# GLA stage: dividing the evacuation of the turned key rows between two engines, and letting TensorE enter the stage before Pool has finished the gate products

A Trainium2 kernel in raw Bass, reviewed for correctness before it was run.

## The reference

~~~python
import math
import jax, jax.numpy as jnp
from jax import lax
import numpy as np
D_MODEL = 1024
BATCH = 1
SEQ = 128
DEPTH = 2
DEC_BATCH = 1
DEC_SEQ = 512
PAST_LEN = 128
GRID_W = 64
HEAD_DIM = 64
GQA_HEADS = 8
GQA_KV_HEADS = 2
GQA_GROUP = GQA_HEADS // GQA_KV_HEADS
GLA_HEADS = 4
GLA_DK = 64
GLA_DV = 128
GLA_RANK = 16
GLA_TAU = 16.0
GLA_CHUNK = 64
DIFF_HEADS = 4
DIFF_DV = 2 * HEAD_DIM
N_BRANCH = 3
BRANCH_W = 512
FFN_HIDDEN = ((8 * D_MODEL + 3 * 256 - 1) // (3 * 256)) * 256
ROPE_THETA = 10000.0
Q_BLOCK = 128
EPS = 1e-6
SPLIT_SIZES = (
    GQA_HEADS * HEAD_DIM, GQA_KV_HEADS * HEAD_DIM, GQA_KV_HEADS * HEAD_DIM,
    GLA_HEADS * GLA_DK, GLA_HEADS * GLA_DK, GLA_HEADS * GLA_DV, 2 * GLA_RANK, GLA_HEADS * GLA_DV,
    DIFF_HEADS * 2 * HEAD_DIM, DIFF_HEADS * 2 * HEAD_DIM, DIFF_HEADS * DIFF_DV,
    N_BRANCH * D_MODEL,
)
N_IN = sum(SPLIT_SIZES)
kernel_name = 'hybrid_diffusion_gqa_gla_diffattn_step'
def rms_norm(x, g):
    x32 = x.astype(jnp.float32)
    y = x32 * lax.rsqrt(jnp.mean(x32 * x32, axis=-1, keepdims=True) + EPS)
    return (y * g.astype(jnp.float32)).astype(x.dtype)
def split_columns(z):
    points, acc = [], 0
    for s in SPLIT_SIZES[:-1]:
        acc += s
        points.append(acc)
    return jnp.split(z, points, axis=-1)
def axial_rope_angles(n_tokens):
    n_rows = n_tokens // GRID_W
    row = jnp.repeat(jnp.arange(n_rows, dtype=jnp.float32), GRID_W)
    col = jnp.tile(jnp.arange(GRID_W, dtype=jnp.float32), n_rows)
    n_freq = HEAD_DIM // 4
    freqs = ROPE_THETA ** (-jnp.arange(n_freq, dtype=jnp.float32) / n_freq)
    return row[:, None] * freqs, col[:, None] * freqs
def rope_half(x, ang):
    ang = ang.reshape((1, ang.shape[0]) + (1,) * (x.ndim - 3) + (ang.shape[-1],))
    cos, sin = jnp.cos(ang), jnp.sin(ang)
    x1, x2 = jnp.split(x, 2, axis=-1)
    return jnp.concatenate([x1 * cos - x2 * sin, x2 * cos + x1 * sin], axis=-1)
def apply_axial_rope(x, angles):
    ang_row, ang_col = angles
    x32 = x.astype(jnp.float32)
    half = HEAD_DIM // 2
    out = jnp.concatenate([rope_half(x32[..., :half], ang_row), rope_half(x32[..., half:], ang_col)], axis=-1)
    return out.astype(x.dtype)
def sweep_query_blocks(fn, q):
    b, n = q.shape[:2]
    nb = n // Q_BLOCK
    blocks = jnp.moveaxis(q.reshape((b, nb, Q_BLOCK) + q.shape[2:]), 1, 0)
    out = lax.map(fn, blocks)
    return jnp.moveaxis(out, 0, 1).reshape((b, n) + out.shape[3:])
def gqa_block(q, k, v):
    s = jnp.einsum('bqkgd,bskd->bkgqs', q, k).astype(jnp.float32) * (HEAD_DIM ** -0.5)
    p = jax.nn.softmax(s, axis=-1).astype(v.dtype)
    return jnp.einsum('bkgqs,bskd->bqkgd', p, v)
def diff_block(q, k, v, lam):
    s = jnp.einsum('bqhmd,bshmd->bhmqs', q, k).astype(jnp.float32) * (HEAD_DIM ** -0.5)
    p = jax.nn.softmax(s, axis=-1)
    p = p[:, :, 0] - lam * p[:, :, 1]
    return jnp.einsum('bhqs,bshe->bqhe', p.astype(v.dtype), v)
def gla_chunked(q, k, v, log_a, s0):
    b, n, h, dk = q.shape
    dv = v.shape[-1]
    nc = n // GLA_CHUNK
    f32 = jnp.float32
    q = q.astype(f32).reshape(b, nc, GLA_CHUNK, h, dk)
    k = k.astype(f32).reshape(b, nc, GLA_CHUNK, h, dk)
    v = v.astype(f32).reshape(b, nc, GLA_CHUNK, h, dv)
    cum = jnp.cumsum(log_a.astype(f32).reshape(b, nc, GLA_CHUNK, h, dk), axis=2)
    last = cum[:, :, -1]
    q_dec = q * jnp.exp(cum)
    k_inv = k * jnp.exp(-cum)
    k_to_end = k * jnp.exp(last[:, :, None] - cum)
    mask = jnp.tril(jnp.ones((GLA_CHUNK, GLA_CHUNK), dtype=bool))
    a = jnp.where(mask, jnp.einsum('bcihd,bcjhd->bchij', q_dec, k_inv), 0.0)
    o_intra = jnp.einsum('bchij,bcjhe->bcihe', a, v)
    ds = jnp.einsum('bcjhd,bcjhe->bchde', k_to_end, v)
    def step(s, inp):
        decay, d = inp
        return decay[..., None] * s + d, s
    s_final, s_prev = lax.scan(step, s0.astype(f32), (jnp.moveaxis(jnp.exp(last), 1, 0), jnp.moveaxis(ds, 1, 0)))
    s_prev = jnp.moveaxis(s_prev, 0, 1)
    o_inter = jnp.einsum('bcihd,bchde->bcihe', q_dec, s_prev)
    return (o_intra + o_inter).reshape(b, n, h, dv), s_final
def gla_bidirectional(q, k, v, log_a, s0):
    o_f, s_f = gla_chunked(q, k, v, log_a[:, :, 0], s0[:, 0])
    flip = lambda t: jnp.flip(t, axis=1)
    o_b, s_b = gla_chunked(flip(q), flip(k), flip(v), flip(log_a[:, :, 1]), s0[:, 1])
    return o_f + flip(o_b), jnp.stack([s_f, s_b], axis=1)
def token_mixers(h, p, l, angles, ctx):
    b, n = h.shape[:2]
    (gq, gk, gv, lq, lk, lv, lr, lgo, dq, dk, dv, merge) = split_columns(h @ p['w_in'][l])
    gq = rms_norm(gq.reshape(b, n, GQA_HEADS, HEAD_DIM), p['gqa_q_norm'][l])
    gk = rms_norm(gk.reshape(b, n, GQA_KV_HEADS, HEAD_DIM), p['gqa_k_norm'][l])
    gv = gv.reshape(b, n, GQA_KV_HEADS, HEAD_DIM)
    dq = rms_norm(dq.reshape(b, n, DIFF_HEADS, 2, HEAD_DIM), p['diff_q_norm'][l])
    dk = rms_norm(dk.reshape(b, n, DIFF_HEADS, 2, HEAD_DIM), p['diff_k_norm'][l])
    dv = dv.reshape(b, n, DIFF_HEADS, DIFF_DV)
    if angles is not None:
        gq, gk = apply_axial_rope(gq, angles), apply_axial_rope(gk, angles)
        dq, dk = apply_axial_rope(dq, angles), apply_axial_rope(dk, angles)
    if ctx is None:
        gk_all, gv_all, dk_all, dv_all = gk, gv, dk, dv
        s0 = jnp.zeros((b, 2, GLA_HEADS, GLA_DK, GLA_DV), jnp.float32)
    else:
        c_gk, c_gv, c_state, c_dk, c_dv = ctx
        gk_all = jnp.concatenate([gk, c_gk.astype(gk.dtype)], axis=1)
        gv_all = jnp.concatenate([gv, c_gv.astype(gv.dtype)], axis=1)
        dk_all = jnp.concatenate([dk, c_dk.astype(dk.dtype)], axis=1)
        dv_all = jnp.concatenate([dv, c_dv.astype(dv.dtype)], axis=1)
        s0 = c_state
    gqa_out = sweep_query_blocks(lambda qb: gqa_block(qb, gk_all, gv_all),
                                 gq.reshape(b, n, GQA_KV_HEADS, GQA_GROUP, HEAD_DIM)).reshape(b, n, BRANCH_W)
    lq = lq.reshape(b, n, GLA_HEADS, GLA_DK) * (GLA_DK ** -0.5)
    lk = lk.reshape(b, n, GLA_HEADS, GLA_DK)
    lv = lv.reshape(b, n, GLA_HEADS, GLA_DV)
    z = jnp.einsum('bnzr,zrf->bnzf', lr.reshape(b, n, 2, GLA_RANK), p['gla_alpha_up'][l]) + p['gla_alpha_bias'][l]
    log_a = (jax.nn.log_sigmoid(z.astype(jnp.float32)) / GLA_TAU).reshape(b, n, 2, GLA_HEADS, GLA_DK)
    o_gla, s_new = gla_bidirectional(lq, lk, lv, log_a, s0)
    gla_out = rms_norm(o_gla.astype(h.dtype), p['gla_out_norm'][l]) * jax.nn.silu(lgo.reshape(b, n, GLA_HEADS, GLA_DV))
    gla_out = gla_out.reshape(b, n, BRANCH_W)
    lam_init = 0.8 - 0.6 * math.exp(-0.3 * l)
    lp = p['diff_lambda'][l].astype(jnp.float32)
    lam = jnp.exp(jnp.sum(lp[0] * lp[1])) - jnp.exp(jnp.sum(lp[2] * lp[3])) + lam_init
    d_out = sweep_query_blocks(lambda qb: diff_block(qb, dk_all, dv_all, lam), dq)
    diff_out = (rms_norm(d_out, p['diff_sub_norm'][l]) * (1.0 - lam_init)).reshape(b, n, BRANCH_W)
    outs = jnp.stack([gqa_out, gla_out, diff_out], axis=2)
    y = jnp.einsum('bnie,ied->bnid', outs, p['w_branch'][l])
    gates = jax.nn.sigmoid(merge.reshape(b, n, N_BRANCH, D_MODEL))
    mixed = jnp.sum(gates * y, axis=2) @ p['w_out'][l]
    return mixed, (gk, gv, s_new.astype(h.dtype), dk, dv)
def layer(x, cond, p, l, angles, ctx):
    mod = jax.nn.silu(cond) @ p['w_mod'][l] + p['b_mod'][l]
    sh1, sc1, g1, sh2, sc2, g2 = jnp.split(mod, 6, axis=-1)
    h = rms_norm(x, p['norm1'][l]) * (1.0 + sc1) + sh1
    mixed, ctx_out = token_mixers(h, p, l, angles, ctx)
    x = x + g1 * mixed
    h = rms_norm(x, p['norm2'][l]) * (1.0 + sc2) + sh2
    a, u = jnp.split(h @ p['w_ffn_in'][l], 2, axis=-1)
    x = x + g2 * ((jax.nn.silu(a) * u) @ p['w_ffn_out'][l])
    return x, ctx_out
def setup_inputs(seed: int = 0) -> dict:
    key = jax.random.key(seed)
    ks = jax.random.split(key, 32)
    nrm = lambda k, shape, s=1.0: jax.random.normal(k, shape, jnp.float32) * s
    gain = lambda k, shape: 1.0 + 0.02 * jax.random.normal(k, shape, jnp.float32)
    return {
        'x_prompt': nrm(ks[0], (BATCH, SEQ, D_MODEL)),
        'x_sample': nrm(ks[1], (DEC_BATCH, DEC_SEQ, D_MODEL)),
        'c': nrm(ks[2], (DEC_BATCH, D_MODEL)),
        'cache_gqa_k': nrm(ks[3], (DEC_BATCH, DEPTH, PAST_LEN, GQA_KV_HEADS, HEAD_DIM)),
        'cache_gqa_v': nrm(ks[4], (DEC_BATCH, DEPTH, PAST_LEN, GQA_KV_HEADS, HEAD_DIM)),
        'state_gla': nrm(ks[5], (DEC_BATCH, DEPTH, 2, GLA_HEADS, GLA_DK, GLA_DV)),
        'cache_diff_k': nrm(ks[6], (DEC_BATCH, DEPTH, PAST_LEN, DIFF_HEADS, 2, HEAD_DIM)),
        'cache_diff_v': nrm(ks[7], (DEC_BATCH, DEPTH, PAST_LEN, DIFF_HEADS, DIFF_DV)),
        'c_ctx': nrm(ks[8], (D_MODEL,)),
        'w_mod': nrm(ks[9], (DEPTH, D_MODEL, 6 * D_MODEL), 0.5 * D_MODEL ** -0.5),
        'b_mod': nrm(ks[10], (DEPTH, 6 * D_MODEL), 0.01),
        'norm1': gain(ks[11], (DEPTH, D_MODEL)),
        'norm2': gain(ks[12], (DEPTH, D_MODEL)),
        'w_in': nrm(ks[13], (DEPTH, D_MODEL, N_IN), D_MODEL ** -0.5),
        'gqa_q_norm': gain(ks[14], (DEPTH, HEAD_DIM)),
        'gqa_k_norm': gain(ks[15], (DEPTH, HEAD_DIM)),
        'gla_alpha_up': nrm(ks[16], (DEPTH, 2, GLA_RANK, GLA_HEADS * GLA_DK), GLA_RANK ** -0.5),
        'gla_alpha_bias': nrm(ks[17], (DEPTH, 2, GLA_HEADS * GLA_DK), 0.1),
        'gla_out_norm': gain(ks[18], (DEPTH, GLA_DV)),
        'diff_q_norm': gain(ks[19], (DEPTH, HEAD_DIM)),
        'diff_k_norm': gain(ks[20], (DEPTH, HEAD_DIM)),
        'diff_lambda': nrm(ks[21], (DEPTH, 4, HEAD_DIM), 0.1),
        'diff_sub_norm': gain(ks[22], (DEPTH, DIFF_DV)),
        'w_branch': nrm(ks[23], (DEPTH, N_BRANCH, BRANCH_W, D_MODEL), BRANCH_W ** -0.5),
        'w_out': nrm(ks[24], (DEPTH, D_MODEL, D_MODEL), D_MODEL ** -0.5),
        'w_ffn_in': nrm(ks[25], (DEPTH, D_MODEL, 2 * FFN_HIDDEN), D_MODEL ** -0.5),
        'w_ffn_out': nrm(ks[26], (DEPTH, FFN_HIDDEN, D_MODEL), FFN_HIDDEN ** -0.5),
    }
def reference(x_prompt, x_sample, c, cache_gqa_k, cache_gqa_v, state_gla, cache_diff_k, cache_diff_v,
              c_ctx, w_mod, b_mod, norm1, norm2, w_in, gqa_q_norm, gqa_k_norm, gla_alpha_up, gla_alpha_bias,
              gla_out_norm, diff_q_norm, diff_k_norm, diff_lambda, diff_sub_norm, w_branch, w_out,
              w_ffn_in, w_ffn_out):
    p = {
        'w_mod': w_mod, 'b_mod': b_mod, 'norm1': norm1, 'norm2': norm2, 'w_in': w_in,
        'gqa_q_norm': gqa_q_norm, 'gqa_k_norm': gqa_k_norm, 'gla_alpha_up': gla_alpha_up,
        'gla_alpha_bias': gla_alpha_bias, 'gla_out_norm': gla_out_norm, 'diff_q_norm': diff_q_norm,
        'diff_k_norm': diff_k_norm, 'diff_lambda': diff_lambda, 'diff_sub_norm': diff_sub_norm,
        'w_branch': w_branch, 'w_out': w_out, 'w_ffn_in': w_ffn_in, 'w_ffn_out': w_ffn_out,
    }
    y_prompt = x_prompt
    cond_ctx = c_ctx[None, None, :]
    ctx_tensors = []
    for l in range(DEPTH):
        y_prompt, ctx_t = layer(y_prompt, cond_ctx, p, l, None, None)
        ctx_tensors.append(ctx_t)
    new_gqa_k = jnp.stack([t[0] for t in ctx_tensors], axis=1)
    new_gqa_v = jnp.stack([t[1] for t in ctx_tensors], axis=1)
    new_state_gla = jnp.stack([t[2] for t in ctx_tensors], axis=1)
    new_diff_k = jnp.stack([t[3] for t in ctx_tensors], axis=1)
    new_diff_v = jnp.stack([t[4] for t in ctx_tensors], axis=1)
    angles = axial_rope_angles(x_sample.shape[1])
    y_sample = x_sample
    cond_lat = c[:, None, :]
    for l in range(DEPTH):
        ctx = (cache_gqa_k[:, l], cache_gqa_v[:, l], state_gla[:, l], cache_diff_k[:, l], cache_diff_v[:, l])
        y_sample, _ = layer(y_sample, cond_lat, p, l, angles, ctx)
    return (y_prompt, y_sample, new_gqa_k, new_gqa_v, new_state_gla, new_diff_k, new_diff_v)
_drawn_inputs = setup_inputs
def setup_inputs(seed=0):
    import zlib
    import numpy as np
    out = dict(_drawn_inputs(seed))
    spreads = {}
    factors = {'cache_gqa_k': 8.0,
     'cache_gqa_v': 7.8,
     'state_gla': 8.0,
     'norm2': 6.828,
     'gqa_q_norm': 8.0,
     'gqa_k_norm': 7.666,
     'gla_out_norm': 22.955,
     'diff_q_norm': 8.0,
     'diff_k_norm': 2.916,
     'diff_lambda': 3.588,
     'diff_sub_norm': 30.863,
     'cache_diff_k': 8.0,
     'cache_diff_v': 8.0}
    for name, (base, spread) in spreads.items():
        noise = np.random.default_rng([zlib.crc32(name.encode()), seed]).standard_normal(out[name].shape)
        drawn = base * np.exp(spread * noise) if base else spread * noise
        out[name] = __import__('jax').numpy.asarray(drawn.astype(out[name].dtype))
    for name, factor in factors.items():
        out[name] = (out[name] * factor).astype(out[name].dtype)
    return out
~~~

## The kernel before

This version passed the check below.

Parts that the change does not touch are left out, as marked.

~~~python
import math
from contextlib import ExitStack, contextmanager
import numpy as np
import concourse.bass as bass
from concourse import mybir
F32 = mybir.dt.float32
F32R = mybir.dt.float32r
I32 = mybir.dt.int32
ACT = mybir.ActivationFunctionType
ALU = mybir.AluOpType
AX = mybir.AxisListType
ds = bass.ds
P = 128
D = 1024
KT = D // P
DEPTH = 2
SEQ, DEC, PAST = 128, 512, 128
TT = (SEQ + DEC) // P
CTX = TT - 1
HALF = 320
TILE_AT = [0, 128, 384, 512, 256]
POS = [0, 1, 3, 4, 2]
T = 2 * HALF
HD = 64
BW = 512
RANK = 16
TAU = 16.0
CH = 64
NCH = T // CH
FF = 2816
FT = FF // P
EPS = 1e-6
SLAB = 2048
BLK = 512
W256 = 256
MG = 32
C_GQ, C_GK, C_GV, C_LQ, C_LK, C_LV, C_LR, C_LGO, C_DQ, C_DK, C_DV, C_MG = (
    0, 512, 640, 768, 1024, 1280, 1792, 1824, 2336, 2848, 3360, 3872)
K_ID, K_ONE, K_LAM = 0, 128, 258
K_COLS = 264
G_MF, G_MB, G_CM, G_COLS = 0, 128, 256, 256 + T
RING = 10
ROW_BANK = [0, 1, 2, 3, 4, 5, 6, 7, 0, 1]
ROW_BACK = [2, 2, 10, 10, 10, 10, 10, 10, 8, 8]
# ... lines 45 to 75 left out
SOFTWARE_DMA = ("small_params",)
class Stages:
    def __init__(self, nc, ctx):
        self.nc, self.ctx, self.sem_sets, self.turn, self.sems = nc, ctx, ([], []), 0, {}
        self.whole, self.last_matmul, self.stage, self.early, self.open = None, None, 0, (), ()
        self.near = {engine: ctx.enter_context(nc.semaphore(f"near_{engine}")) for engine in ("pool", "act")}
        self.nears = {"pool": 0, "act": 0}
        self.ended = {engine: ctx.enter_context(nc.semaphore(f"ended_{engine}")) for engine in ("sp", "pool", "act", "dve")}
# ... lines 84 to 134 left out
        self.g_s = [at(f"g_s{u}", [P, NCH, P], 5120 * u) for u in range(4)]
        self.g_ker = at("g_ker", [P, 4, TT, P], x0 + 51200)
        self.g_am = at("g_am", [P, 2, 2, 2, P], x1 + 10240)
        self.g_au = at("g_au", [32, 2, 256], x1 + 14336)
# ... lines 139 to 195 left out
        self.ps = ctx.enter_context(nc.psum_tensor("ps", [P, 8, 512], F32))
    def at(self, name, shape, offset, dt=F32):
        return self.nc.alloc_sbuf_tensor_at(name, shape, dt, offset=16512 + offset)
    def sem(self, name):
        if name not in self.sems:
            pool, used = self.sem_sets[self.turn], len(self.sems) - sum(n in SOFTWARE_DMA for n in self.sems)
            if name in SOFTWARE_DMA:
                self.sems[name] = self.ctx.enter_context(self.nc.semaphore(name))
                return self.sems[name]
            if len(pool) == used:
                pool.append(self.ctx.enter_context(self.nc.semaphore(f"set{self.turn}_{used}")))
# ... lines 207 to 209 left out
    def block(self):
        yield self.whole
        if self.last_matmul is not None:
            self.border()
    def border(self):
        self.stage += 1
        k, ended = self.stage, self.ended
        matmuls, count, early = self.sem(self.last_matmul[0]), self.last_matmul[1], self.early
        used = [s.num for s in self.sems.values()]
        @self.whole.sync
# ... lines 220 to 241 left out
        def _(pe):
            for engine in ("pool", "dve", "act"):
                if engine not in early:
                    pe.wait_ge(ended[engine], k)
                elif engine in self.near:
                    pe.wait_ge(self.near[engine], self.nears[engine])
        self.sems, self.last_matmul, self.turn, self.early, self.open = {}, None, 1 - self.turn, (), early
    def near_end(self, eng, name):
        eng.sem_inc(self.near[name], 1)
        self.nears[name] += 1
# ... lines 252 to 380 left out
UNITS = [(hp, dr) for hp in range(2) for dr in range(2)]
# ... lines 382 to 420 left out
def gate_exps(nc, m, act, u):
# ... lines 422 to 425 left out
    if u == 3:
        act.wait_ge(m.sem("unit_done"), 3 * 1 + 3)
    nc.scalar.activation(eq, b[:, :], ACT.Exp, scale=1.0 / TAU).then_inc(m.sem("gate_exp"), 1)
    nc.scalar.activation(ek, b[:, :], ACT.Exp, scale=-1.0 / TAU).then_inc(m.sem("gate_exp"), 1)
# ... lines 430 to 444 left out
def gate_scale(nc, m, pool, u):
    hp, dr = UNITS[u]
    qd, ki, ke, eq, ek = unit_buffers(m, u)
    done = m.sem("unit_done")
    if dr == 1:
        pool.wait_ge(done, 3 * u)
    pool.wait_ge(m.sem("gate_exp"), 4 * u + 4)
    nc.gpsimd.tensor_tensor(ke, m.lT[:, 2 + hp, :], ke, ALU.mult).then_inc(done, 1)
    nc.gpsimd.tensor_tensor(qd, m.lT[:, hp, :], eq, ALU.mult).then_inc(done, 1)
    if dr == 1:
        pool.wait_ge(done, 3 * u + 1)
    nc.gpsimd.tensor_tensor(ki, m.lT[:, 2 + hp, :], ek, ALU.mult).then_inc(done, 1)
def attention_slabs():
    WIDE = 512
    return [(C_GQ, WIDE, 0), (C_GQ, WIDE, 1), (C_DQ, WIDE, 0), (C_DQ, WIDE, 1), (C_GK, W256, 1),
            (C_DK, WIDE, 0), (C_DK, WIDE, 1), (C_DV, WIDE, 0), (C_DV, WIDE, 1)]
def raw_slot(s):
    return (s + 1) % 2
def load_attention_slab(sp, m, d, L, s, sem):
    c0, cols, part = attention_slabs()[s]
    load_w_rows(sp, m, d, L, c0, cols, part, raw_slot(s), sem)
def spill_x(sp, m, d):
    sp.dma_start(d["x_spill"], flat(m.xT[:, :, :])).then_inc(m.sem("x_spilled"), 16)
def gla(nc, m, d, L, ahead):
    run = [list(range(0, 7)) + [8, 9], list(range(7, 0, -1)) + [9, 8]]
    blank = [8, 9]
    def ds_at(idx, rows=slice(0, P)):
        tt, half = idx // 2, idx % 2
        return m.ps[rows, 2, half * P:(half + 1) * P] if tt == CTX else m.ps[rows, half, tt * P:(tt + 1) * P]
    m.last_matmul, m.early = ("q_half_done", 10), ("act",)
    with m.block() as block:
        @block.sync
        def _(sp):
            def store(u):
                hp, dr = UNITS[u]
                sp.wait_ge(m.sem("state_done"), u + 1)
                sp.dma_start(d["new_state_gla"][0, ds(L, 1), dr, 2 * hp:2 * hp + 2, :, :].
                             rearrange("a h k e -> (a h k) e"), m.g_s[u][:, blank[dr], :]
                             ).then_inc(m.sem("state_out"), 16)
            for s in range(ahead):
                sp.sem_inc(m.sem(f"slab_loaded{s}"), 16)
            for s in range(ahead, 2):
                load_attention_slab(sp, m, d, L, s, m.sem(f"slab_loaded{s}"))
            for u, (hp, dr) in enumerate(UNITS):
                sp.dma_start(m.g_s[u][:, (0, 7)[dr], :],
                             d["state_gla"][0, ds(L, 1), dr, 2 * hp:2 * hp + 2, :, :].
                             rearrange("a h k e -> (a h k) e")).then_inc(m.sem(f"state_in{u}"), 16)
            for s in (2, 3):
                sp.wait_ge(m.sem("slab_low"), s - 1)
                load_attention_slab(sp, m, d, L, s, m.sem(f"slab_loaded{s}"))
            sp.wait_ge(m.sem("ds_done"), 4)
            sp.dma_start(m.r_tab[:, :, :, :], d["const_rope"]).then_inc(m.sem("rope_tables"), 16)
            for u in range(4):
                store(u)
            sp.wait_ge(m.sem("slab_loaded3"), 16)
            sp.wait_ge(m.sem("state_out"), 64)
        @block.gpsimd
        def _(pool):
            lg = m.lg[:, :, :].rearrange("p t (h c) -> p (t h) c", c=P)
            pool.wait_ge(m.sem("slab_low"), 2)
            nc.gpsimd.tensor_tensor(lg, lg, m.g_on[:, :].unsqueeze(1).broadcast_to([P, 20, P]), ALU.mult
                                    ).then_inc(m.sem("lg_gained"), 1)
            pool.wait_ge(m.sem("ds_done"), 4)
            pool.wait_ge(m.sem("rope_tables"), 16)
            for kind in range(4):
                w = m.gains[:, L, kind, :].unsqueeze(1).broadcast_to([P, TT, HD])
                nc.gpsimd.tensor_tensor(m.r_c[:, kind, :, :], m.r_tab[:, 0, :, :], w, ALU.mult).then_inc(m.sem("tables"), 1)
                nc.gpsimd.tensor_tensor(m.r_s[:, kind, :, :], m.r_tab[:, 1, :, :], w, ALU.mult).then_inc(m.sem("tables"), 1)
            pool.wait_ge(m.sem("tables"), 8)
        @block.scalar
        def _(act):
            def ker_rows(u):
                act.wait_ge(m.sem("ke_turned"), u + 1)
                nc.scalar.activation(m.g_ker[:, u, :, :].rearrange("p t c -> p (t c)"),
                                     m.ps[:, 2 * u:2 * u + 2, :].rearrange("p b c -> p (b c)")[:, 0:T], ACT.Copy
                                     ).then_inc(m.sem("ke_rows"), 1)
            def slab_high(s):
                act.wait_ge(m.sem(f"slab_loaded{s}"), 16)
                if s >= 2:
                    act.wait_ge(m.sem("q_half_done"), 8)
                nc.scalar.activation(m.wH[:, s % 2, :], m.raw[:, raw_slot(s), :], ACT.Copy).then_inc(m.sem("slab_high"), 1)
            def q_rows(tt):
                act.wait_ge(m.sem("q_half_done"), 2 * tt + 2 if tt < 3 else 6 + tt)
                nc.scalar.activation(m.rq[:, 0:4, tt, :], m.ps[:, 1 if tt == 4 else 3, :].rearrange("p (b c) -> p b c", c=P), ACT.Copy
                                     ).then_inc(m.sem("q_copied"), 1)
            def squares(hp, tt):
                act.wait_ge(m.sem("o_summed"), 5 * hp + tt + 1)
                for hh in range(2):
                    g, n = 10 * hp + 2 * tt + hh, 10 * hp + 2 * tt + hh
                    if n >= 2:
                        act.wait_ge(m.sem("o_squared"), n - 1)
                    nc.scalar.activation(m.g_sq[:, hh, :], m.glr[:, tt, (2 * hp + hh) * P:(2 * hp + hh + 1) * P], ACT.Square,
                                         accum_out=m.g_st[:, g:g + 1]).then_inc(m.sem("o_squared"), 1)
            def std(hp):
                half = slice(10 * hp, 10 * hp + 10)
                act.wait_ge(m.sem("o_squared"), 10 * hp + 10)
                nc.scalar.activation(m.g_st[:, 20:40][:, half], m.g_st[:, half], ACT.Sqrt, scale=1.0 / P,
                                     bias=m.cst[:, K_LAM + 4:K_LAM + 5]).then_inc(m.sem("o_std"), 1)
            slab_high(0)
            ker_rows(0)
            ker_rows(1)
            ker_rows(2)
            ker_rows(3)
            slab_high(1)
            q_rows(0)
            for a in range(2 * TT):
                if a in (1, 3):
                    q_rows((a + 1) // 2)
                squares(a // TT, a % TT)
                if a % TT == TT - 1:
                    std(a // TT)
            slab_high(2)
            m.near_end(act, "act")
            q_rows(3)
            q_rows(4)
        @block.tensor
        def _(pe):
            for u in range(4):
                if u == 2 + L:
                    m.all_ended(pe)
                for tt in range(TT):
                    last = nc.tensor.transpose(m.ps[:, 2 * u + tt // 4, (tt % 4) * P:(tt % 4 + 1) * P],
                                               tok(unit_buffers(m, u)[2], tt), m.cst[:, K_ID:K_ID + P])
                last.then_inc(m.sem("ke_turned"), 1)
            def state_steps(u):
                hp, _ = UNITS[u]
                pe.wait_ge(m.sem("ke_rows"), max(2, u + 1))
                if u:
                    pe.wait_ge(m.sem("state_done"), u)
                for idx in [8, 0, 1, 2, 3, 4, 5, 6, 7, 9]:
                    tt, half = idx // 2, idx % 2
                    if idx == 9:
                        pe.wait_ge(m.sem("ds_first"), u + 1)
                    for hh in range(2):
                        last = nc.tensor.matmul(ds_at(idx, slice(64 * hh, 64 * hh + 64)),
                                                m.g_ker[64 * half:64 * half + 64, u, tt, 64 * hh:64 * hh + 64],
                                                m.lv[64 * half:64 * half + 64, tt, (2 * hp + hh) * P:(2 * hp + hh + 1) * P],
                                                start=True, stop=True)
                    if idx == 8:
                        last.then_inc(m.sem("ds_first"), 1)
                last.then_inc(m.sem("ds_done"), 1)
            def scores(a):
                hp, tt = a // TT, a % TT
                pe.wait_ge(m.sem("ke_rows"), 4)
                if a >= 1:
                    pe.wait_ge(m.sem("a_masked"), a)
                for dr in range(2):
                    qd, ki, *_ = unit_buffers(m, 2 * hp + dr)
                    for hh in range(2):
                        h = slice(64 * hh, 64 * hh + 64)
                        last = nc.tensor.matmul(m.ps[:, 6 + hh, dr * P:(dr + 1) * P], tok(ki[h, :], tt), tok(qd[h, :], tt),
                                                start=True, stop=True)
                last.then_inc(m.sem("a_done"), 1)
            def outputs(a):
                hp, tt = a // TT, a % TT
                pe.wait_ge(m.sem("a_masked"), a + 1)
                pe.wait_ge(m.sem("state_done"), 2 * hp + 2)
                if a >= 1:
                    pe.wait_ge(m.sem("o_summed"), a)
                for hh in range(2):
                    for dr in range(2):
                        nc.tensor.matmul(m.ps[:, 4 + hh, 0:P], m.g_am[:, a % 2, hh, dr, :],
                                         m.lv[:, tt, (2 * hp + hh) * P:(2 * hp + hh + 1) * P],
                                         start=(dr == 0), stop=False, skip_group_check=True)
                for dr in range(2):
                    qd = unit_buffers(m, 2 * hp + dr)[0]
                    for turn in range(2):
                        for hh in range(2):
                            half = (hh + turn) % 2
                            idx = 2 * tt + half
                            if idx == blank[dr]:
                                continue
                            q = chunk_pos(idx) * CH
                            last = nc.tensor.matmul(m.ps[64 * half:64 * half + 64, 4 + hh, 0:P],
                                                    qd[64 * hh:64 * hh + 64, q:q + CH],
                                                    m.g_s[2 * hp + dr][64 * hh:64 * hh + 64, idx, :],
                                                    start=False, stop=(dr == 1), skip_group_check=True)
                last.then_inc(m.sem("o_done"), 1)
            def q_half(tt, part):
                if tt == 0:
                    pe.wait_ge(m.sem("slab_low"), part + 1)
                if part == 0:
                    if tt == 0:
                        pe.wait_ge(m.sem("ke_rows"), 2)
                    elif tt == 4:
                        pe.wait_ge(m.sem("state_done"), 4)
                    else:
                        pe.wait_ge(m.sem("q_copied"), tt)
                wh, wl = (w[:, part, :].rearrange("p (k c) -> p k c", c=512) for w in (m.wH, m.wL))
                row_part(nc, m, wh, wl, tt, 1 if tt == 4 else 3, 512, part).then_inc(m.sem("q_half_done"), 1)
            state_steps(0)
            scores(0)
            q_half(0, 0)
            state_steps(1)
            q_half(0, 1)
            for a in range(2 * TT):
                if a + 1 < 2 * TT:
                    scores(a + 1)
                if a < 4:
                    q_half(1 + a // 2, a % 2)
                elif a == 6:
                    q_half(3, 0)
                outputs(a)
                if a == 0:
                    state_steps(2)
                elif a == 2:
                    state_steps(3)
            q_half(4, 0)
            q_half(3, 1)
            q_half(4, 1)
        @block.vector
        def _(dve):
# ... lines 657 to 680 left out
                    dve.wait_ge(m.sem("o_done"), a - 1)
                msk = m.g_cst[:, G_MF:G_MF + 2 * P].bitcast(I32)
                nc.vector.copy_predicated(m.g_am[:, a % 2, :, :, :].rearrange("p h r c -> p h (r c)"),
                                          msk.unsqueeze(1).broadcast_to([P, 2, 2 * P]), m.ps[:, 6:8, 0:2 * P]
                                          ).then_inc(m.sem("a_masked"), 1)
            def out(a):
                hp, tt = a // TT, a % TT
                dve.wait_ge(m.sem("o_done"), a + 1)
                nc.vector.tensor_copy(m.glr[:, tt, hp * 256:(hp + 1) * 256].rearrange("p (h c) -> p h c", h=2),
                                      m.ps[:, 4:6, 0:P]).then_inc(m.sem("o_summed"), 1)
            def slab_low(s):
                dve.wait_ge(m.sem("slab_high"), s + 1)
                nc.vector.tensor_tensor(m.wL[:, s % 2, :], m.raw[:, raw_slot(s), :], m.wH[:, s % 2, :].bitcast(F32),
                                        ALU.subtract).then_inc(m.sem("slab_low"), 1)
            def inverse(hp):
                dve.wait_ge(m.sem("o_std"), hp + 1)
                return order.step(nc.vector.reciprocal(m.g_st[:, 40 + 10 * hp:50 + 10 * hp],
                                                       m.g_st[:, 20 + 10 * hp:30 + 10 * hp]))
            def gate(hp, tt):
                for hh in range(2):
                    c = slice((2 * hp + hh) * P, (2 * hp + hh + 1) * P)
                    g = 40 + 10 * hp + 2 * tt + hh
                    order.step(nc.vector.scalar_tensor_tensor(out=m.glr[:, tt, c], in0=m.glr[:, tt, c],
                                                              scalar=m.g_st[:, g:g + 1], in1=m.lg[:, tt, c],
                                                              op0=ALU.mult, op1=ALU.mult))
            slab_low(0)
            chain(0, range(9))
            mask(0)
            slab_low(1)
            chain(1, range(9))
            for a in range(2 * TT):
                if a + 1 < 2 * TT:
                    mask(a + 1)
                if a == 1:
                    chain(2, range(0, 5))
                elif a == 2:
                    chain(2, range(5, 9))
                elif a == 3:
                    chain(3, range(0, 5))
                elif a == 4:
                    chain(3, range(5, 9))
                if a == 6:
                    dve.wait_ge(m.sem("lg_gained"), 1)
                    done = inverse(0)
                    dve.wait_ge(*done)
                if a >= 6:
                    gate(0, a - 6)
                out(a)
            gate(0, 4)
            done = inverse(1)
            dve.wait_ge(*done)
            for tt in range(TT):
                gate(1, tt)
            slab_low(2)
def project_attention(nc, m, d, L):
    slabs = attention_slabs()
# ... lines 737 to 746 left out
    turn_at, add_at = (8, 1), 8
    more = L + 1 < DEPTH
    turns = {3: [(c, m.rq, c, TT, 0, 1 + c // 2) for c in range(4)],
             4: [(3 + c, m.rq, 4 + c, TT, 0, 3) for c in range(2)],
# ... lines 751 to 753 left out
    def consumed(s):
        if slabs[s][2] == 0:
            return m.sem("half_done"), sum(part == 0 for _, _, part in slabs[:s + 1])
        return m.sem("tile_done"), 5 * group[s] + 5
    m.last_matmul, m.early = ("tile_done", 5 * group[n - 1] + 5), ("act",)
    with m.block() as block:
        @block.sync
        def _(sp):
# ... lines 762 to 776 left out
            for j in (10, 11):
                sp.wait_ge(m.sem("mod_used"), j - 1)
                load_mod(j)
            if more:
                sp.wait_ge(m.sem("low_ready"), n)
                for j in range(2):
# ... lines 783 to 790 left out
            sp.wait_ge(m.sem("caches"), 6 * 16)
            if more:
                for j in range(2):
                    sp.wait_ge(m.sem(f"attention_mod{j}"), 16)
        @block.scalar
        def _(act):
# ... lines 797 to 836 left out
            for s in range(begin, n):
                if begin < s < n - 1:
                    high(s + 1)
                for tt in range(TT):
# ... lines 841 to 843 left out
                    if (s, tt) == (n - 1, TT - 1):
                        act.wait_ge(m.sem("tile_copied"), t)
                        act.wait_ge(m.sem("turned_copied"), turn)
                        m.near_end(act, "act")
                    if slabs[s][2]:
                        act.wait_ge(m.sem("tile_done"), t + 1)
# ... lines 850 to 970 left out
KEYS = [[0, 1, 2, 3, TT], [TT, 0, 1, 2, 3]]
def attention(nc, m, d, L, nxt):
    more = L + 1 < DEPTH
    steps = []
    for qt in range(CTX):
# ... lines 976 to 978 left out
    S = len(steps)
# ... lines 980 to 982 left out
    parts_of = {"gqa": 2, "diff": 1, "ctx gqa": 1, "ctx diff": 1}
    pairs = 4 if more else 0
    mod_at = {6 * p - 2: p for p in range(1, pairs)}
    turn_at = {6 * p - 1: p // 2 for p in range(1, pairs, 2)}
# ... lines 987 to 991 left out
    of_step.append([])
    if more:
        add_chunk(0, 0, None, 0, "act")
    first_mods = of_step.pop()
# ... lines 996 to 1018 left out
    def turned(s):
        return done_of(max(c for c in of_step[s] if chunks[c][1]))
    def bank(c):
        return m.ps[:, 6 + c % 2, :]
# ... lines 1023 to 1030 left out
    def quad_st(s):
        kind, _, j = steps[s]
        return m.a_q[:, (0 if kind == "ctx gqa" else 2) + j // 2, :]
    m.last_matmul, m.early = ("chunk_done", done_of(len(chunks) - 1)), ("pool", "act", "dve")
    with m.block() as block:
        @block.sync
        def _(sp):
# ... lines 1038 to 1042 left out
            for j in range(2 * pairs):
# ... lines 1044 to 1049 left out
                if j == 3:
                    store_values(sp)
            if not more:
                store_values(sp)
            for j in range(2):
                next_load(sp, m, nxt, j, *(("slab_used", 2 * pairs - 3 + j) if more else ()))
            next_loaded(sp, m, nxt)
            sp.wait_ge(m.sem("v_stored"), 32)
# ... lines 1058 to 1156 left out
        def _(pool):
            m.near_end(pool, "pool")
            for s, (kind, qt, j) in enumerate(steps):
                if kind in ("diff", "ctx diff"):
# ... lines 1161 to 1165 left out
        def _(act):
            m.near_end(act, "act")
            def exp(s, half):
                if half == 0:
# ... lines 1170 to 1223 left out
        def _(dve):
            order = Signal(m.sem("dve_order"))
            def maximum(s):
                dve.wait_ge(m.sem("scores"), s + 1)
                if steps[s][1] < CTX:
                    ins = nc.vector.tensor_reduce(m.a_st[:, s, 0:2], both(s), AX.X, ALU.max, negate=True)
                else:
                    ins = nc.vector.tensor_reduce(quad_st(s)[:, 0:4].rearrange("p (b j) -> p b j", b=2), quad(s),
                                                  AX.X, ALU.max, negate=True)
                ins.then_inc(m.sem("maximum"), 1)
            def weigh(s):
# ... lines 1235 to 1312 left out
            order.step(affine(nc, m, dve, order, L, 1))
            if more:
                dve.wait_ge(*freed(max(turn_chunk.values())))
                order.step(affine(nc, m, dve, order, L + 1, 0))
def add_gated(nc, m, k, gate_col, pair, signal):
# ... lines 1318 to 1332 left out
OUT, IN, SEVEN, BACK, COLS, ROWS = "w_out", "w_ffn_in", "w_ffn_in by seven", "w_ffn_out", "w_in columns", "w_in rows"
# ... lines 1334 to 1341 left out
def number_tiles(slabs, norms):
# ... lines 1343 to 1366 left out
    for x in bank:
        old = [y for y in bank if bank[y] // 2 == bank[x] // 2 - 4]
        before[x] = max(old) if old else None
    return tiles, z_tiles, norm_tile, t, {x: bank[x] % 8 for x in bank}, before
def slabs_ahead(slabs):
    ahead, split = [], 1
    for n, slab in enumerate(slabs):
        first = list(range(split, min(n + 2, len(slabs))))
        split = max(split, n + 2)
        second = [split] if z_after(slab) and split < len(slabs) else []
        split += len(second)
# ... lines 1378 to 1422 left out
    sp.dma_start(m.g_on[:, :], d["gla_out_norm"][ds(L, 1), :].rearrange("a c -> (a c)").
                 partition_broadcast(P)).then_inc(ld, 16)
    for z in range(2):
        sp.dma_start(m.g_ab[:, z, :], d["gla_alpha_bias"][ds(L, 1), z, :].rearrange("a (h p) -> p (a h)", p=P),
                     allow_slow_non_contiguous=True).then_inc(ld, 16)
def zero_gla(pool, m):
    pool.memset(m.g_au[:, :, :], 0.0).then_inc(m.sem("au_zero"), 1)
    pool.memset(m.g_am[:, :, :, :, :], 0.0).then_inc(m.sem("am_zero"), 1)
def copy_gla_tile(nc, m, act, slab, c, bank, done):
    kind, _, _, s = slab
    act.wait_ge(m.sem("tile_done"), done)
    if kind == ROWS:
        dst = m.lv if s < 2 else m.lg
        nc.scalar.activation(dst[:, c, :], m.ps[:, bank, :], ACT.Copy if s < 2 else ACT.Silu
                             ).then_inc(m.sem("tile_copied"), 1)
    else:
        nc.scalar.activation(halves(m.lr[:, :] if s == 4 else m.lT[:, s + c, :]), m.ps[:, bank:bank + 2, 0:HALF], ACT.Copy,
                             scale=(HD ** -0.5 if s == 0 else 1.0)).then_inc(m.sem("tile_copied"), 1)
def pool_gates(nc, m, pool):
    for first in (0, 2):
        for u in (first, first + 1):
            gate_subtract(nc, m, pool, u)
        for u in (first, first + 1):
            gate_to_end(nc, m, pool, u)
        for u in (first, first + 1):
            gate_scale(nc, m, pool, u)
def head(nc, m, d):
    slabs = gla_slabs()
    N = len(slabs)
    at_load = loads_of(slabs)
    order8 = [0, 4, 1, 5, 2, 6, 3, 7]
    tiles, z_tiles, _, total, bank, before = number_tiles(slabs, {})
    lr_copied = tiles[1][0] + 1
    m.last_matmul, m.early = ("tile_done", total), ("act",)
    with m.block() as block:
        @block.sync
        def _(sp):
            def mod(q):
                sp.dma_start(m.head_w[q][:, :, :], k_tiles(d["w_mod"], 0, order8[q] * W256, W256)
                             ).then_inc(m.sem(f"mod_loaded{q}"), 16)
            sp.dma_start(m.cst[:, :], d["const_all"]).then_inc(m.sem("constants"), 16)
            for tt in range(TT):
                src = d["x_sample"][0, tt * P:(tt + 1) * P, :] if tt < CTX else d["x_prompt"][0, :, :]
                sp.dma_start(m.x_in[:, tt, :], src).then_inc(m.sem(f"row{tt}"), 16)
            for q in range(2):
                mod(q)
            load_slab(sp, m, d, 0, 0, slabs[0], m.sem("slab_loaded0"))
            for q in range(2, 8):
                mod(q)
            for n in range(1, N + 1):
                if n == 2:
                    sp.wait_ge(m.sem("slab_used"), 8)
                elif n > 2:
                    if slabs[n - 3][0] == ROWS and slabs[n - 3][3] % 2 == 0:
                        sp.wait_ge(m.sem("half_done"), slabs[n - 3][3] // 2 + 1)
                    else:
                        sp.wait_ge(m.sem("tile_done"), tiles[n - 3][-1] + 1)
                if n == N:
                    load_attention_slab(sp, m, d, 0, 0, m.sem("attention_slab"))
# ... lines 1482 to 1508 left out
        def _(act):
# ... lines 1510 to 1550 left out
            for n, slab in enumerate(slabs):
# ... lines 1552 to 1558 left out
                for c, t in enumerate(tiles[n]):
                    if t == total - 1:
                        act.wait_ge(m.sem("tile_copied"), t)
                        m.near_end(act, "act")
                    copy_gla_tile(nc, m, act, slab, c, bank[t], t + 1)
                    if slab[0] == ROWS and slab[3] == 1 and c in (1, 3):
# ... lines 1565 to 1656 left out
        def _(pe):
# ... lines 1658 to 1710 left out
            for n in range(1, N):
# ... lines 1712 to 1725 left out
                for u, t in zip(z_after(slabs[n]), z_tiles[n]):
                    pe.wait_ge(m.sem("tile_copied"), max(before[t] + 1, lr_copied))
                    pe.wait_ge(m.sem("gla_params"), 6 * 16)
                    gate_z(nc, m, u, bank[t] // 2).then_inc(m.sem("tile_done"), 1)
A11, A12, A21, A22, S1, S2, S3, S4 = range(8)
FACTOR = {"P1": A11, "P2": A12, "P3": S4, "P4": A22, "P5": S1, "P6": S2, "P7": S3}
BANK = {"P1": 0, "P6": 0, "P7": 0, "P4": 0, "P2": 1, "P5": 2, "P3": 2}
def tail_slabs(more):
    slabs = [(OUT, 0, KT, s) for s in range(4)]
    for f0, nf in ((0, 8), (8, 8), (16, 6)):
        slabs += [(IN if f0 + f < 2 else SEVEN, f0, KT, f) for f in range(nf)]
        slabs += [(BACK, f0, nf, s) for s in range(4)]
    return slabs + (gla_slabs() if more else [])
def load_tail_slab(sp, m, d, L, n, slab, sem):
    kind, f0, nk, s = slab
# ... lines 1741 to 1765 left out
class TailPlan:
    def __init__(self, slabs, norms, turned_slabs=()):
# ... lines 1768 to 1789 left out
        for n, slab in enumerate(slabs):
# ... lines 1791 to 1871 left out
            for u in z_after(slab):
# ... lines 1873 to 1876 left out
                pair, ev = pair + 1, ev + 1
        self.total, self.copied = ev, copied
        at = {key: e for events in self.events for key, e in events.items()}
        self.blocks = [(n, what, half, at[key]) for n, what, half, key in self.blocks]
# ... lines 1881 to 1884 left out
    def due(self, slabs, lead_of_products):
        at, ready = {}, -1
        for b in range(6, len(self.blocks)):
            lead = lead_of_products if slabs[self.blocks[b][0]][0] == SEVEN else 8
            ready = max(ready, self.blocks[b - lead][3]) if b >= lead else -1
            at.setdefault(ready, []).append(b)
        return at
# ... lines 1892 to 1895 left out
def tail(nc, m, d, L):
    more = L + 1 < DEPTH
    slabs = tail_slabs(more)
    N = len(slabs)
    norms = {4: 0}
    if more:
        norms[N - 7] = 1
    turned_slabs = () if more else range(N - 4, N)
    plan = TailPlan(slabs, norms, turned_slabs)
    x_slabs = [range(4), range(N - 11, N - 7)] if more else [range(4)]
    x_freed = [[plan.x_freed[n, c] for n in at for c in range(2)] for at in x_slabs]
    on_act = [1, 2, 3, 5, 6, 7]
    shifted_by_dve = [k for k in range(KT) if k not in on_act]
    f_of, count = {}, 0
    for n, slab in enumerate(slabs):
        if slab[0] in (IN, SEVEN):
            f_of[n] = count
            count += 1
    seven = [n for n in range(N) if slabs[n][0] == SEVEN]
    def n_x(j, k):
        return (m.n_x0 if k < 4 else m.n_x1)[:, k % 4, :] if j == 0 else m.n_x[:, k % 4, :]
    def used(b):
        return m.sem("tile_done"), plan.blocks[b - 8][3] + 1
    def block_source(b):
        n, what, half, _ = plan.blocks[b]
        if slabs[n][0] != SEVEN:
            return block_raw(m, n, slabs[n], what, half)
        if what in (A11, A12, A22):
            return block_raw(m, n, slabs[n], int(what == A22), int(what != A11))
        if what in (S1, S2):
            return (m.f_s1 if what == S1 else m.f_s2)[:, :].rearrange("p (k c) -> p k c", k=4)
        return ring_block(m.ring_sum, b, 4)
    def summed(b):
        n, what, _, _ = plan.blocks[b]
        if slabs[n][0] != SEVEN or what in (A11, A12, A22):
            return 0
        return 4 * seven.index(n) + {S1: 1, S2: 2, S3: 3, S4: 4}[what]
    m.last_matmul, m.early = (("tile_done", plan.total), ("act",)) if more else (None, ())
    with m.block() as block:
        @block.sync
        def _(sp):
            for j in range(2):
                sp.sem_inc(m.sem(f"slab_loaded{j}"), 16)
            for n in range(2, N):
                sp.wait_ge(m.sem("w_low"), (plan.index(n - 2, A22) if slabs[n - 2][0] == SEVEN else plan.last_block[n - 2]) + 1)
                load_tail_slab(sp, m, d, L + (slabs[n][0] in (COLS, ROWS)), n, slabs[n], m.sem(f"slab_loaded{n % 2}"))
                if n == 3:
                    for j in range(4):
                        sp.dma_start(m.fmod[j][:, :, :], k_tiles(d["w_mod"], L, (20 + j) * W256, W256)
                                     ).then_inc(m.sem(f"mod_loaded{j}"), 16)
                if more and n == N - 4:
                    sp.wait_ge(m.sem("tile_done"), plan.event[N - 7, 1] + 1)
                    load_gla_params(sp, m, d, L + 1)
                    spill_x(sp, m, d)
            if more:
                for s in range(2):
                    sp.wait_ge(m.sem("w_low"), plan.last_block[N - 2 + s] + 1)
                    load_attention_slab(sp, m, d, L + 1, s, m.sem("attention_slabs"))
                sp.wait_ge(m.sem("gla_params"), 6 * 16)
                sp.wait_ge(m.sem("x_spilled"), 16)
                sp.wait_ge(m.sem("attention_slabs"), 2 * 16)
            else:
                for s in range(4):
# ... lines 1959 to 1965 left out
        def _(pool):
# ... lines 1967 to 1981 left out
            norm(0)
            if more:
                norm(1)
                pool.wait_ge(m.sem("tile_done"), plan.event[N - 7, 1] + 1)
# ... lines 1986 to 1988 left out
        def _(act):
# ... lines 1990 to 2051 left out
            for n, slab in enumerate(slabs):
# ... lines 2053 to 2099 left out
                else:
                    for (_, c), event in events.items():
                        if kind == COLS or s % 2:
                            if event == plan.total - 1:
                                act.wait_ge(m.sem("tile_copied"), plan.copied - 1)
                                m.near_end(act, "act")
                            copy_gla_tile(nc, m, act, slab, c, plan.banks[n, c][0], event + 1)
                            if kind == ROWS and s == 1 and c in (1, 3):
# ... lines 2108 to 2304 left out
        def _(pe):
# ... lines 2306 to 2389 left out
            for n, slab in enumerate(slabs):
# ... lines 2391 to 2423 left out
                else:
                    aH, aL = (m.gH, m.gL) if kind == BACK else (m.hH, m.hL)
                    for c in range(len(plan.events[n])):
# ... lines 2427 to 2432 left out
                        if n in turned_slabs:
                            for k in range(0 if s == 1 and c == 0 else 2 * s + c - 1, 2 * s + c):
                                turn(k)
                    if n == N - 1 and not more:
                        turn(KT - 1)
                for u, _, _, pair in plan.z[n]:
# ... lines 2439 to 2442 left out
SPLIT_AHEAD = 6
PRODUCT_ORDER = ["P1", "P2", "P6", "P5", "P7", "b0", "P4", "P3", "b1"]
PLAIN_GATES = 2
class MergePlan:
# ... lines 2447 to 2477 left out
    def due(self, lead):
        at, ready = {}, -1
        for b in range(4, len(self.blocks)):
            ready = max(ready, self.blocks[b - lead][1]) if b >= 8 else -1
            at.setdefault(ready, []).append(b)
        return at
def merge_block(buf, b, nk=4):
    return buf[(b + 2) % 8][:, 0:nk * P].rearrange("p (k c) -> p k c", k=nk)
def merge(nc, m, d, L, nxt):
# ... lines 2487 to 2524 left out
    def used(b):
        return m.sem("tile_done"), plan.blocks[b - 8][1] + 1
    m.last_matmul = "out_done", 1
    with m.block() as block:
        @block.sync
# ... lines 2530 to 2923 left out
OUTS = [("y_prompt", (1, SEQ, D)), ("y_sample", (1, DEC, D)), ("new_gqa_k", (1, DEPTH, SEQ, 2, HD)),
        ("new_gqa_v", (1, DEPTH, SEQ, 2, HD)), ("new_state_gla", (1, DEPTH, 2, 4, HD, P)),
        ("new_diff_k", (1, DEPTH, SEQ, 4, 2, HD)), ("new_diff_v", (1, DEPTH, SEQ, 4, P))]
def kernel(**inputs):
# ... lines 2928 to 2931 left out
    for name, a in {**inputs, **constants()}.items():
        a = np.ascontiguousarray(a)
        arrays[f"in_{name}"] = a
        d[name] = nc.dram_tensor(f"in_{name}", a.shape, F32, kind="ExternalInput").ap()
    for name, shape in OUTS:
        d[name] = nc.dram_tensor(f"out_{name}", shape, F32, kind="ExternalOutput").ap()
    d["x_spill"] = nc.dram_tensor("x_spill", (P, KT * T), F32, kind="Internal").ap()
# ... lines 2939 to 2942 left out
~~~

## The change

The start of the GLA stage is made shorter. The copies of the first two units' turned keys out of PSUM move from ScalarE to VectorE under a semaphore of their own, so that both engines empty banks at once, and the second weight residue is computed one step earlier. In the head and in the first layer's tail, Pool signals that it is near its end once units 0 to 2 are scaled. TensorE can then begin turning those units' keys while Pool is still scaling unit 3.

~~~diff
--- before.py
+++ after.py
@@ -467,8 +467,10 @@
     sp.dma_start(d["x_spill"], flat(m.xT[:, :, :])).then_inc(m.sem("x_spilled"), 16)
 def gla(nc, m, d, L, ahead):
     run = [list(range(0, 7)) + [8, 9], list(range(7, 0, -1)) + [9, 8]]
     blank = [8, 9]
+    def ke_source(u):
+        return m.ps[:, 2 * u:2 * u + 2, :].rearrange("p b c -> p (b c)")[:, 0:T]
     def ds_at(idx, rows=slice(0, P)):
         tt, half = idx // 2, idx % 2
         return m.ps[rows, 2, half * P:(half + 1) * P] if tt == CTX else m.ps[rows, half, tt * P:(tt + 1) * P]
     m.last_matmul, m.early = ("q_half_done", 10), ("act",)
@@ -514,10 +516,9 @@
         @block.scalar
         def _(act):
             def ker_rows(u):
                 act.wait_ge(m.sem("ke_turned"), u + 1)
-                nc.scalar.activation(m.g_ker[:, u, :, :].rearrange("p t c -> p (t c)"),
-                                     m.ps[:, 2 * u:2 * u + 2, :].rearrange("p b c -> p (b c)")[:, 0:T], ACT.Copy
+                nc.scalar.activation(m.g_ker[:, u, :, :].rearrange("p t c -> p (t c)"), ke_source(u), ACT.Copy
                                      ).then_inc(m.sem("ke_rows"), 1)
             def slab_high(s):
                 act.wait_ge(m.sem(f"slab_loaded{s}"), 16)
                 if s >= 2:
@@ -540,10 +541,8 @@
                 act.wait_ge(m.sem("o_squared"), 10 * hp + 10)
                 nc.scalar.activation(m.g_st[:, 20:40][:, half], m.g_st[:, half], ACT.Sqrt, scale=1.0 / P,
                                      bias=m.cst[:, K_LAM + 4:K_LAM + 5]).then_inc(m.sem("o_std"), 1)
             slab_high(0)
-            ker_rows(0)
-            ker_rows(1)
             ker_rows(2)
             ker_rows(3)
             slab_high(1)
             q_rows(0)
@@ -567,9 +566,11 @@
                                                tok(unit_buffers(m, u)[2], tt), m.cst[:, K_ID:K_ID + P])
                 last.then_inc(m.sem("ke_turned"), 1)
             def state_steps(u):
                 hp, _ = UNITS[u]
-                pe.wait_ge(m.sem("ke_rows"), max(2, u + 1))
+                pe.wait_ge(m.sem("first_ke_rows"), 2)
+                if u >= 2:
+                    pe.wait_ge(m.sem("ke_rows"), u - 1)
                 if u:
                     pe.wait_ge(m.sem("state_done"), u)
                 for idx in [8, 0, 1, 2, 3, 4, 5, 6, 7, 9]:
                     tt, half = idx // 2, idx % 2
@@ -584,9 +585,9 @@
                         last.then_inc(m.sem("ds_first"), 1)
                 last.then_inc(m.sem("ds_done"), 1)
             def scores(a):
                 hp, tt = a // TT, a % TT
-                pe.wait_ge(m.sem("ke_rows"), 4)
+                pe.wait_ge(m.sem("ke_rows"), 2)
                 if a >= 1:
                     pe.wait_ge(m.sem("a_masked"), a)
                 for dr in range(2):
                     qd, ki, *_ = unit_buffers(m, 2 * hp + dr)
@@ -624,9 +625,9 @@
                 if tt == 0:
                     pe.wait_ge(m.sem("slab_low"), part + 1)
                 if part == 0:
                     if tt == 0:
-                        pe.wait_ge(m.sem("ke_rows"), 2)
+                        pe.wait_ge(m.sem("first_ke_rows"), 2)
                     elif tt == 4:
                         pe.wait_ge(m.sem("state_done"), 4)
                     else:
                         pe.wait_ge(m.sem("q_copied"), tt)
@@ -702,12 +703,16 @@
                     g = 40 + 10 * hp + 2 * tt + hh
                     order.step(nc.vector.scalar_tensor_tensor(out=m.glr[:, tt, c], in0=m.glr[:, tt, c],
                                                               scalar=m.g_st[:, g:g + 1], in1=m.lg[:, tt, c],
                                                               op0=ALU.mult, op1=ALU.mult))
+            for u in range(2):
+                dve.wait_ge(m.sem("ke_turned"), u + 1)
+                nc.vector.tensor_copy(m.g_ker[:, u, :, :].rearrange("p t c -> p (t c)"), ke_source(u)
+                                      ).then_inc(m.sem("first_ke_rows"), 1)
             slab_low(0)
             chain(0, range(9))
+            slab_low(1)
             mask(0)
-            slab_low(1)
             chain(1, range(9))
             for a in range(2 * TT):
                 if a + 1 < 2 * TT:
                     mask(a + 1)
@@ -1444,17 +1449,20 @@
             gate_subtract(nc, m, pool, u)
         for u in (first, first + 1):
             gate_to_end(nc, m, pool, u)
         for u in (first, first + 1):
+            if u == 3:
+                pool.wait_ge(m.sem("unit_done"), 3 * 3)
+                m.near_end(pool, "pool")
             gate_scale(nc, m, pool, u)
 def head(nc, m, d):
     slabs = gla_slabs()
     N = len(slabs)
     at_load = loads_of(slabs)
     order8 = [0, 4, 1, 5, 2, 6, 3, 7]
     tiles, z_tiles, _, total, bank, before = number_tiles(slabs, {})
     lr_copied = tiles[1][0] + 1
-    m.last_matmul, m.early = ("tile_done", total), ("act",)
+    m.last_matmul, m.early = ("tile_done", total), ("act", "pool")
     with m.block() as block:
         @block.sync
         def _(sp):
             def mod(q):
@@ -1929,9 +1937,9 @@
         n, what, _, _ = plan.blocks[b]
         if slabs[n][0] != SEVEN or what in (A11, A12, A22):
             return 0
         return 4 * seven.index(n) + {S1: 1, S2: 2, S3: 3, S4: 4}[what]
-    m.last_matmul, m.early = (("tile_done", plan.total), ("act",)) if more else (None, ())
+    m.last_matmul, m.early = (("tile_done", plan.total), ("act", "pool")) if more else (None, ())
     with m.block() as block:
         @block.sync
         def _(sp):
             for j in range(2):
~~~

## The check

The check is the build for the chip, then a run in the instruction-level simulator with its race detector on. The run must end, and the outputs must be finite and agree with the reference within bounds. The ways it can end:

A. it passes
B. a data race: two accesses to the same memory (SBUF, PSUM or DRAM) that nothing orders, a PSUM bank conflict among them
C. a semaphore race: a wait that different increments can meet, or an increment or clear that is not ordered with a wait and can change what the wait sees
D. deadlock or hang: instructions wait on each other for ever, whether the build finds the cycle, the simulator stops, or the run times out
E. NaN or inf turns up in an output or on the way
F. wrong values: finite, but they differ from the reference by more than the check allows
G. a read of memory that was never written or still holds another tile's data, or an access out of bounds
H. the build refuses the kernel: no space, an operand or instruction that the hardware rules do not allow, or a check of the builder such as low-precision accumulation
I. the chip stops the program with an error

## The review, before the run

**Early entry of TensorE, the riskiest part.**
- Pool now runs `pool.wait_ge(m.sem("unit_done"), 3 * 3)` and then `near_end`. `gate_scale` increments `unit_done` three times per unit, in order 0, 1, 2, 3. A value of 9 therefore means that `ke`, `qd` and `ki` of units 0 to 2 have landed.
- The border makes TensorE wait for `near["pool"]` at the count known when it is built: 1 after head, 2 after attention(0), 3 after tail(0), 4 after attention(1). All increments come from Pool in program order, so no wait can be met by a wrong one.
- Before `m.all_ended(pe)`, TensorE turns units 0 and 1 for L=0 (`u == 2 + L`), and units 0 to 2 for L=1. These are exactly units that `near` covers. Unit 3's `ke`, and every `qd` and `ki`, are read after `all_ended`.
- `all_ended` is not shown. `self.open = early` and attention's three-engine `early` both indicate that it walks the open engines, which now include Pool.
- Unit 3's scaling runs beside the turns. It writes `ke`, `qd` and `ki` of unit 3 only. Units 0 to 2 had to survive that write in the old version too, so these buffers cannot overlap theirs. TensorE writes only PSUM, which Pool cannot touch (the Trainium skill, "PSUM — Partial Sum Buffer").
- ScalarE's last tile copy may still be reading PSUM. The `near_end(act)` signal and the `all_ended` position that guard it are unchanged. VectorE is still waited for in full.

**PSUM banks of the turned keys.**
- Unit u occupies banks 2u and 2u+1. VectorE reads banks 0 to 3 after `ke_turned` 1 and 2. ScalarE reads banks 4 to 7 after `ke_turned` 3 and 4. The two readers share no bank.
- `state_steps` overwrites banks 0, 1 and 2, and waits for `first_ke_rows` 2.
- `q_half(0, 0)` overwrites bank 3 and waits for the same value.
- `scores` writes banks 6 and 7 after `ke_rows` 2, which now means the copies of units 2 and 3. `outputs` writes banks 4 and 5 later on TensorE, behind that same wait.

**Counts.** `first_ke_rows` receives two increments and is waited for at 2. `ke_rows` now receives two; its waits are 2 in `scores`, and `u - 1`, which is 1 for u=2 and 2 for u=3. No old wait for 4 is left. `g_ker[u]` is written before each `state_steps(u)` reads it.

**Deadlock.**
- VectorE's copies need only the first two turns. The `all_ended` between turns waits for the previous stage alone.
- `slab_low(1)` before `mask(0)` needs `slab_high(1)`. That needs `ker_rows(3)`, so only the fourth turn, and `slab_loaded1`, which SP loads or increments without a wait.
- TensorE reaches `scores(0)` before `q_half(0, 1)`, so `mask(0)` and `slab_low(1)` cannot block each other.
- `chain(1)` still follows `state_steps(1)`, which needs `state_done` 1 from `chain(0)`.

**Buffers of the moved residue.** `slab_low(1)` writes `wL` slot 1 after `chain(0)`, so after all turns. SP reloads `raw` for slab 3 only at `slab_low` 2. Pool's gain on `lg` starts slightly sooner and touches no operand of `mask(0)`.

**Operands and numerics.** `ke_source` is the old expression. Source and destination are both fp32, [128, 640]. A VectorE copy of PSUM over two banks is legal, and `out` already does one. The values are unchanged.

**Least trust.** The hidden part of `border` deserves the least. VectorE now writes `g_ker` as the first thing in the stage. If its border did not wait for Pool, and `g_ker` shared memory with unit 3's exponentials, that would be a race. SP's unguarded state loads into `g_s` at the start of the same stage suggest that the border is a full barrier for every engine but TensorE.

Chances: A 0.88, B 0.06, C 0.01, D 0.02, E 0.005, F 0.01, G 0.005, H 0.01, I 0.00.

Forecast: A.

## The result

The version passed the check. It also gave the right result on a Trainium2 chip.

## An earlier try

An earlier version of this change failed with a data race:

~~~text
RaceCondition: Single-core race (core 0)
READ(u5_101) without proper synchronization with prior op WRITE(u5_101) which is Pool instruction #114, but this READ is only synchronized with Pool instructions through #113.
Prior Instruction I-8660 :  PL TensorTensor wait:S[set1_21]>=12 out=[dt.float32@u5_101_set:[[640, 128], [1, 640]]] in=[dt.float32@lT_95_set+1920:[[2560, 128], [1, 640]], dt.float32@u5_101_set:[[640, 128], [1, 640]]] op=AluOpType.mult  update:S[set1_20]++1
Current Instruction I-15792 :  PE Matmult out=[dt.float32@ps_set+2048:[[4096, 128], [1, 128]]] in=[dt.float32@cst_55_set:[[264, 128], [1, 128]], dt.float32@u5_101_set:[[640, 128], [1, 128]]] start_tensor_calc=True stop_tensor_calc=True is_transpose=True tile_size=(128, 128) tile_position=(0, 0) 
~~~

From that version to this one:

~~~diff
--- before.py
+++ after.py
@@ -1443,22 +1443,22 @@
     else:
         nc.scalar.activation(halves(m.lr[:, :] if s == 4 else m.lT[:, s + c, :]), m.ps[:, bank:bank + 2, 0:HALF], ACT.Copy,
                              scale=(HD ** -0.5 if s == 0 else 1.0)).then_inc(m.sem("tile_copied"), 1)
 def pool_gates(nc, m, pool):
     for first in (0, 2):
         for u in (first, first + 1):
             gate_subtract(nc, m, pool, u)
         for u in (first, first + 1):
             gate_to_end(nc, m, pool, u)
-        if first:
-            pool.wait_ge(m.sem("to_end"), 4)
-            m.near_end(pool, "pool")
         for u in (first, first + 1):
+            if u == 3:
+                pool.wait_ge(m.sem("unit_done"), 3 * 3)
+                m.near_end(pool, "pool")
             gate_scale(nc, m, pool, u)
 def head(nc, m, d):
     slabs = gla_slabs()
     N = len(slabs)
     at_load = loads_of(slabs)
     order8 = [0, 4, 1, 5, 2, 6, 3, 7]
     tiles, z_tiles, _, total, bank, before = number_tiles(slabs, {})
     lr_copied = tiles[1][0] + 1
     m.last_matmul, m.early = ("tile_done", total), ("act", "pool")
~~~

## Which parts matter

Each of these was run through the same check:

- the change without its part at lines 571 to 588 (from `pe.wait_ge(m.sem("ke_rows"), max(2, u + 1))`) of the kernel before: failed with a data race ("RaceCondition: Single-core race (core 0) / READ(g_ker_117) without proper synchronization with prior op WRITE(g_ker_117) which is DVE instruction #75, but this READ is only synchronized with DVE instructions through #74. / Prior Instruction I-1885 : DVE TensorCopy wait:S[set1_16]>=1 out=[dt.float32@g_ker_117_set:[[2560, 128], [1, 640]]] in=[dt.float32@ps_set:[[4096, 128], [1, 640]]]  update:S[set1_25]++1")
- the change without its part at lines 628 to 628 (from `pe.wait_ge(m.sem("ke_rows"), 2)`) of the kernel before: passed the check
- the change without its part at lines 706 to 1448 (from `slab_low(0)`) of the kernel before: deadlocked ("DeadlockException: Deadlock detected! / simulate(): machine quiescent with 47 timeline(s) still parked — deadlock: /   core 0 I-1334: parked on SemWait { wait: SyncWait { sync_type: semaphore, id: 172, ant_name: Some("set1_6"), wait_mode: sem_ge_imm, wait_value: Some(2), wait_reg: None }, receive_overhead_ns: 0 }")

## Why

**Early entry against Pool's scaling.** For L=0 TensorE turns units 0 and 1 ahead of `m.all_ended(pe)`. For L=1 it turns units 0 to 2 there, because of `if u == 2 + L`. Each turn reads `unit_buffers(m, u)[2]`, which is `ke`, and `gate_scale` writes that buffer in its first multiply.

Pool now signals only after `pool.wait_ge(m.sem("unit_done"), 3 * 3)`. Each unit gives three increments and unit 3's are not yet issued, so 9 means that all products of units 0 to 2 are complete.

The earlier try decides this place. It signalled after `to_end` reached 4, before units 2 and 3 were scaled.
- The reported write waits for 12, which is `4 * u + 4` with u=2. Its input `lT_95_set+1920` is row 3 of `lT` (3 × 640), so it is the `ke` multiply of unit 2.
- The reported read writes `ps_set+2048`, which is bank 4, column 0. That is the turn of u=2, tt=0.
- Only for L=1 does this turn precede `all_ended`.

The near signal was therefore one unit's scaling too early for the second layer. The new wait moves it behind exactly that scaling. The wait also has to come before the signal: `near_end` is a bare `eng.sem_inc`, and Trainium's PSUM page says that an increment on a trailing sequencer instruction such as a nop is no completion signal for the engine instructions before it. The `unit_done` increments are attached.

**The split copies.** VectorE copies banks 0 to 3 and signals `first_ke_rows`. ScalarE copies banks 4 to 7 and signals `ke_rows`. `state_steps` waits for both copies of the first semaphore and, from u=2, for `u - 1` of the second.

The run without the part at lines 571 to 588 shows what this carries. The old `max(2, u + 1)` lets `state_steps(0)` pass on ScalarE's two increments, which now stand for units 2 and 3. The detector then names VectorE's copy from `ps_set` into the start of `g_ker`, which is unit 0. The old wait for 4 in `scores(0)`, which follows on TensorE, could never be met by two increments; the race is what was reported.

**The wait in `q_half`.** The run that kept `ke_rows` there passed. `state_steps(0)` stands before `q_half(0, 0)` on TensorE and already waits for `first_ke_rows` 2. Bank 3 is protected by that earlier wait, so this edit makes the dependence plain but is not needed.

**The copies must exist.** The run without the part at lines 706 to 1448 lost the VectorE copies, the moved `slab_low(1)` and Pool's near signal together. Counting semaphores in the order in which the stage first names them gives `set1_6` as `slab_low`. The same count, made for the run without lines 571 to 588, puts `ke_turned` at 16 and `first_ke_rows`, which `q_half` names first there, at 25; the race report above bears this out.

- On TensorE, `state_steps(0)` comes before `scores(0)` and `q_half(0, 1)`. It waits for `first_ke_rows`, which no instruction increments any more.
- On VectorE, `chain(0)` comes before `slab_low(1)`. It presumably needs the states from `state_steps(0)`; its body is left out.
- SP's wait for `s - 1` = 2 and Pool's first wait stand behind `slab_low(1)`, so the parked waiter is one of these two.

This is a missing producer and not a cycle of waits.

**Not settled.** That run bundles three edits, so it isolates neither the moved `slab_low(1)` nor the near signal; each alone is not run. For L=0, ScalarE's wait for `unit_done` 6 in `gate_exps` may already order units 0 and 1 through its own near signal; no run settles this. Part of `border` and the body of `all_ended` are left out, and only the passing runs vouch for them.

## On a chip

The version also gave the right result on a Trainium2 chip, so the open question is narrow: nothing shown says how many runs were made or under what timing. The skill's PSUM page says that two engines in one bank and quadrant at once raise an error and are not arbitrated; by the code, in the copies of the turned keys VectorE reads banks 0 to 3 and ScalarE banks 4 to 7, so those reads cannot meet in a bank.

## The review in hindsight

The forecast was right, and the deciding step was the match between units and signal: TensorE turns "units 0 and 1 for L=0 (`u == 2 + L`), and units 0 to 2 for L=1", and 9 on `unit_done` covers all of those. The earlier try failed at that very boundary, at unit 2 in the second layer, so the count was made where it mattered.

The recount of `ke_rows` was also decisive. "No old wait for 4 is left" and the values 1 and 2 for u=2 and u=3 are among the relations that the run without lines 571 to 588 broke; the race reported there comes from the lost wait for `first_ke_rows` 2 in `state_steps(0)`, which the review also lists.

One point could have been sharper. The review lists `q_half(0, 0)` as protected by its own wait, but `state_steps(0)` stands before it on the same engine with the same wait, and the run without that edit passed. This does not affect the verdict. Naming the hidden `border` as the least trusted place was fair, since no run examines it on its own.

## What to carry to other kernels

When an engine signals that it is nearly done, list every buffer that the early reader touches before the full barrier, in each layer, and check that the signal, or something else that the early engine waits for, follows the completion of the last write of each one, and of the last read of each one that the early engine overwrites; the first layer may be safe where the second is not. Let a bare increment follow a wait on increments that are attached to the producing instructions. When copies move to another engine under a new semaphore, recount every wait on the old one, since a count that is still reached may now stand for other data.
